# A change to a kernel

A Trainium2 kernel in raw Bass. Each change is traced through the code before it is run; then its result is given, and at the end why.

## The inputs

From the reference program:

~~~python
D_MODEL = 1024
BATCH = 1
SEQ = 512
DEPTH = 1
POOL_WIDTH = D_MODEL // 2
POOL_WINDOWS = (2, 4, 8, 16)
N_POOL_GROUPS = len(POOL_WINDOWS)
POOL_GROUP = POOL_WIDTH // N_POOL_GROUPS
HEAD_DIM = 64
N_HEADS = (D_MODEL // 2) // HEAD_DIM
N_KV = 2
HEADS_PER_KV = N_HEADS // N_KV
Q_WIDTH = N_HEADS * HEAD_DIM
KV_WIDTH = N_KV * HEAD_DIM
CMP_STRIDE = 16
CMP_BLOCK = 2 * CMP_STRIDE
CMP_HIDDEN = 4 * HEAD_DIM
SLC_BLOCK = 64
N_SELECT = 16
WINDOW = 512
Q_BLOCK = SLC_BLOCK
ALIBI_MAX = 8.0
MIX_SIZES = (POOL_WIDTH, Q_WIDTH, KV_WIDTH, KV_WIDTH, KV_WIDTH, KV_WIDTH, KV_WIDTH, KV_WIDTH, 3 * N_HEADS, 2 * D_MODEL)
MIX_IN = sum(MIX_SIZES)
V_SLOTS = (3, 5, 7)
D_FF = 2816
ALPHA = (2.0 * DEPTH) ** 0.25
BETA = (8.0 * DEPTH) ** -0.25
LN_EPS = 1e-5
NEG = -1e30
FORCE = 1e9
kernel_name = 'hybrid_pool_nsa_macaron_block'
~~~

The reference program's inputs, by name, type and shape:

~~~text
x: float32 [1, 512, 1024]
c: float32 [1, 1024]
ln_in_g: float32 [1024]
ln_in_b: float32 [1024]
w_ada: float32 [1, 1024, 9216]
b_ada: float32 [1, 9216]
ffn1_w_in: float32 [1, 1024, 5632]
ffn1_w_out: float32 [1, 2816, 1024]
ln1_g: float32 [1, 1024]
ln1_b: float32 [1, 1024]
w_mix_in: float32 [1, 1024, 3864]
pool_w: float32 [1, 4, 128, 128]
pool_scale: float32 [1, 512]
cmp_pos_k: float32 [1, 32, 64]
cmp_k_w1: float32 [1, 2048, 256]
cmp_k_w2: float32 [1, 256, 64]
cmp_pos_v: float32 [1, 32, 64]
cmp_v_w1: float32 [1, 2048, 256]
cmp_v_w2: float32 [1, 256, 64]
w_branch_a: float32 [1, 512, 1024]
w_branch_b: float32 [1, 512, 1024]
w_mix_out: float32 [1, 1024, 1024]
ln2_g: float32 [1, 1024]
ln2_b: float32 [1, 1024]
ffn2_w_in: float32 [1, 1024, 5632]
ffn2_w_out: float32 [1, 2816, 1024]
ln3_g: float32 [1, 1024]
ln3_b: float32 [1, 1024]
~~~

## The kernel

This version passes the check below. Parts that the changes do not touch are left out, as marked.

~~~python
import math
from contextlib import ExitStack
import numpy as np
import concourse.bass as bass
from concourse import mybir
F32 = mybir.dt.float32
F32R = mybir.dt.float32r
ALU = mybir.AluOpType
ACT = mybir.ActivationFunctionType
AX = mybir.AxisListType
P = 128
D = 1024
T = 512
KT = D // P
TT = T // P
# ... lines 16 to 20 left out
STRIDE = 16
N_CMP = T // STRIDE - 1
# ... lines 23 to 32 left out
IN_PANELS = 2 * FT
OUT_PANELS = 3 * KT
# ... lines 35 to 37 left out
B_FFN1 = 0
B_MIX = B_FFN1 + IN_PANELS + OUT_PANELS
B_BRANCH = B_MIX + len(MIX)
B_MIXOUT = B_BRANCH + 3 * KT
B_FFN2 = B_MIXOUT + KT
N_PANELS = B_FFN2 + IN_PANELS + OUT_PANELS
assert B_MIX % 4 == 0 and B_FFN2 % 4 == 0
C_BADA, C_LNG, C_LNB, C_PSCALE, C_C = 0, 72, 104, 136, 140
N_COLS = 148
# ... lines 47 to 49 left out
PAIR_UNITS = [(j, br) for j in range(HPG) for br in range(2)]
NPU = len(PAIR_UNITS)
TURNS = [(0, (0, 1)), (1, (0, 1)), (2, (0,)), (2, (1,)), (3, (0,)), (3, (1,))]
TURN_BANK = [4, 5, 7]
PT_T = 3 * P
# ... lines 55 to 62 stand in the diff
O_X = SBUF_BASE
O_HHI = O_X + 4 * KT * T
O_HLO = O_HHI + 4 * KT * T
O_RAW = O_HLO + 4 * KT * T
O_WHI = O_RAW + 2 * 4096
O_WLO = O_WHI + 4 * 4096
O_ADARAW = O_WLO + 4 * 4096
O_ACC = O_ADARAW + 3 * 2048
O_SCR = O_ACC + 3 * 4096
O_REGION = O_SCR + 4 * 2048
O_CONST = O_REGION + 2 * FT * 4 * T
def need(eng, sem, value):
    if not isinstance(value, int) or value > 0:
        eng.wait_ge(sem, value)
def build(nc, xT, cols, ada_w, ada1, ffn_in, ffn_out, mix_w, pool_w, branch_w, mixout_w,
          w1, w2, pos, ident_in, dist_in, cbias_in, cmask_in, icnt_in, out):
    with ExitStack() as ctx:
        def at(name, shape, offset, dt=F32):
            return nc.alloc_sbuf_tensor_at(name, shape, dt, offset=offset)
        ctx.enter_context(nc.sbuf_tensor("whole", [P, 53200], F32))
        X = at("X", [P, KT, T], O_X)
        h_hi = at("h_hi", [P, KT, T], O_HHI, F32R)
        h_lo = at("h_lo", [P, KT, T], O_HLO, F32R)
# ... lines 86 to 89 left out
        acc = at("acc", [P, 3, 1024], O_ACC)
        scr = at("scr", [P, 4, T], O_SCR)
        hbuf = at("hbuf", [P, KT, T], O_REGION + 20480)
        act_hi = at("act_hi", [P, FT, T], O_REGION, F32R)
        act_lo = at("act_lo", [P, FT, T], O_REGION + FT * 2048, F32R)
# ... lines 95 to 100 stand in the diff
        vT = at("vT", [P, 2, T], R + 16384)
        w1v = at("w1v", [P, PAIRS, 256], R)
        blocks = at("blocks", [P, 4, PAIRS // 2, 64], R + 20480)
        PT = at("PT", [P, 2, 2, PT_LEN], O_ADARAW)
        Pr = at("Pr", [P, 2, 2, P_LEN], R + 20480)
        pads = at("pads", [P, 4, 528], R + 30720)
        hidden = at("hidden", [P, 4, 64], R + 39168)
        cbias = at("cbias", [P, TT, HEADS, N_CMP], R + 40960)
        PcT = at("PcT", [P, GROUPS, T], R + 40960)
        dist = at("dist", [P, T], R + 45056)
        abias = [at("abias0", [P, 2, T], R + 47104), at("abias1", [P, 2, T], R + 16384)]
        Pc = at("Pc", [P, TT, HEADS, CPAD], R + 51200)
        cmask = at("cmask", [P, TT, CPAD], R + 55296)
        G = at("G", [P, TT, 24], R + 55808)
        nmax = at("nmax", [P, 64], R + 56192)
        psumv = at("psumv", [P, 64], R + 56448)
# ... lines 117 to 127 left out
        ident = at("ident", [P, P], o)
        ones = at("ones", [P, P], o + 512)
        VC = at("VC", [P, P], o + 1024)
        colv = at("colv", [P, N_COLS], o + 1536)
        ada = at("ada", [P, 72], o + 2144)
        mod = at("mod", [P, 6, 8], o + 2432)
        cact = at("cact", [P, 8], o + 2624)
# ... lines 135 to 138 left out
        st = at("st", [P, 8, TT], o + 4352)
        colp = at("colp", [P, 24], o + 4480)
        assert o + 4576 <= 229344
        psum = ctx.enter_context(nc.psum_tensor("psum", [P, 8, T], F32))
        def bank(n, w=T):
            return psum[:, n, 0:w]
        def sem(name):
            return ctx.enter_context(nc.semaphore(name))
        raw_landed = [sem(f"raw_landed{i}") for i in range(2)]
        ada_landed = [sem(f"ada_landed{i}") for i in range(3)]
        ada0_landed = [sem(f"ada0_landed{i}") for i in range(KT)]
        x_landed = [sem(f"x_landed{i}") for i in range(4)]
# ... lines 151 to 160 left out
        ada_acc_start = sem("ada_acc_start")
# ... lines 162 to 165 left out
        s_added = sem("s_added")
        q_added = sem("q_added")
        sq_done = sem("sq_done")
        stats_ready = sem("stats_ready")
        stats_small = sem("stats_small")
# ... lines 171 to 180 stand in the diff
        cmp_turned = sem("cmp_turned")
        cmp_hidden_T = sem("cmp_hidden_T")
        var_done = sem("var_done")
        std_done = sem("std_done")
        mod_ready = sem("mod_ready")
# ... lines 186 to 188 left out
        h_hi_done = sem("h_hi_done")
        h_split = sem("h_split")
        x_scaled = sem("x_scaled")
        z_done = sem("z_done")
# ... lines 193 to 253 left out
        def _(sp):
            def panel(p, src, width=1024, slot=None):
                need(sp, split_done, p - 1)
                sp.dma_start(raw[:, slot, 0:width], src).then_inc(raw_landed[slot], 16)
            def ada_unit(phase, step, q):
# ... lines 259 to 261 left out
                sp.dma_start(ada_raw[:, q % 3, :], ada_w[step, :, col:col + 512]).then_inc(
                    ada_landed[q % 3], 16)
            def feed_forward(n):
# ... lines 265 to 275 left out
                for p in range(7 if n == 1 else 0, 8):
                    panel(base + p, ffn_in[n - 1, p // 2, p % 2, :, :], slot=p % 2)
                step(0, True, False)
                with sp.Fori(1, KT) as it:
                    step(it, True)
                with sp.Fori(KT, FT // 2 - 1) as it:
                    step(it, False)
                ob = base + IN_PANELS
                with sp.Fori(0, 2) as it:
                    for m4 in range(4):
                        off = 0
                        for j, kn in enumerate(OUT_SPLIT):
                            i = 3 * m4 + j
                            panel(ob + 12 * it + i,
                                  ffn_out[n - 1, 4 * it + m4, :, off * P:(off + kn) * P],
                                  width=kn * P, slot=i % 2)
                            off += kn
# ... lines 293 to 304 stand in the diff
                p = B_MIX + i
                if name == "poolw":
                    panel(p, pool_w[:, :], width=512, slot=p % 2)
                else:
                    panel(p, mix_w[k8, :, :], slot=p % 2)
                    k8 += 1
            def branch_panel(i):
                m, j = divmod(i, 3)
                if m < KT:
                    src = branch_w[m, :, :] if j == 2 else mix_w[k8 + 2 * m + j, :, :]
                    panel(B_BRANCH + i, src, slot=(B_BRANCH + i) % 2)
            for i in range(5):
                branch_panel(i)
            sp.wait_ge(o_made, NPU - 1)
# ... lines 319 to 323 left out
            for m in range(KT):
                p = B_MIXOUT + m
                panel(p, mixout_w[m, :, :], slot=p % 2)
            feed_forward(2)
            for i, m in enumerate(LAST_ORDER):
                sp.wait_ge(x_scaled, 8 * 3 + i + 1)
                sp.dma_start(out[m, :, :], X[:, m, :]).then_inc(out_stored, 16)
            sp.wait_ge(out_stored, 16 * KT)
# ... lines 332 to 343 stand in the diff
                                 ALU.subtract).then_inc(split_done, 1)
            def splits(start, end):
                head, tail = -(-start // 4), end // 4
                if head >= tail:
                    for p in range(start, end):
                        split(p, p % 4)
                    return
                for p in range(start, 4 * head):
                    split(p, p % 4)
                with gp.Fori(head, tail) as it:
                    for slot in range(4):
# ... lines 355 to 362 stand in the diff
                if j == 1:
                    gp.wait_ge(v_turned, 2)
                for hd in range(2):
                    gp.tensor_scalar(abias[j % 2][:, hd, :], dist[:, :], 2.0 ** -(HPG * hd + j + 1), None,
                                     ALU.mult).then_inc(bias_made, 1)
            def normalize(u):
                gp.wait_ge(scales_made, 2 * u + 1)
                for t in range(TT - 1):
                    for hd in range(2):
# ... lines 372 to 380 stand in the diff
                    alibi(0)
                    splits(B_MIX + MIX.index("kwin") + 1, B_BRANCH)
                    normalize(0)
                    alibi(1)
                    splits(B_BRANCH, B_BRANCH + 2)
                    for u in range(1, NPU):
                        normalize(u)
                        if u in (4, 6):
                            split(B_BRANCH + u // 2, (B_BRANCH + u // 2) % 4)
# ... lines 390 to 400 stand in the diff
            splits(start, N_PANELS)
            gp.wait_ge(z_done, 8 * 3)
            for m in range(POOL_NORM, KT):
                gp.wait_ge(rows_copied, 2 * 1 + 1)
                gp.tensor_tensor(X[:, m, :], X[:, m, :], scr[:, 2, :], ALU.mult).then_inc(pool_scaled, 1)
                gp.wait_ge(rows_copied, 2 * 1 + 2)
                gp.wait_ge(pool_scaled, m - POOL_NORM + 1)
                gp.tensor_tensor(X[:, m, :], X[:, m, :], scr[:, 3, :], ALU.subtract).then_inc(xhat_pool, 1)
        @block.tensor
        def _(pe):
# ... lines 411 to 415 left out
            def panel_over_h(p, wslot, b, h_wait=None):
                pe.wait_ge(split_done, p + 1)
                for k in range(KT):
                    if h_wait is not None:
                        pe.wait_ge(h_split, h_wait + k + 1)
                    ins = product(bank(b), wslot, k, h_hi[:, k, :], h_lo[:, k, :], k == 0, k == KT - 1)
                ins.then_inc(panels_used, 1)
            def turn_modulation(s, b, taken):
                need(pe, ada_taken, taken)
                for m in range(8):
# ... lines 426 to 450 stand in the diff
                def chunk(it, c2, b):
                    c = 2 * it + c2
                    need(pe, hidden_made, cb + c - 1 if b == 2 * c2 else 0)
# ... lines 454 to 466 stand in the diff
                    ins = product(bank(m), (i // 8) % 4, i % 8, h_hi[:, k, :], h_lo[:, k, :], k == 0, k == KT - 1)
                    if i % 8 == 7:
                        ins.then_inc(panels_used, 1)
                chunk(1, 1, 6)
# ... lines 471 to 477 left out
                def out_tiles(it):
                    for m4 in range(4):
# ... lines 480 to 482 left out
                        if not isinstance(it, int) or m >= 2:
                            pe.wait_ge(z_done, zb + m - 1)
                        k = 0
                        for j, kn in enumerate(OUT_SPLIT):
# ... lines 487 to 490 left out
                            for kk in range(kn):
                                ins = product(bank(4 + m4 % 2), i % 4, kk, act_hi[:, k, :],
                                              act_lo[:, k, :], k == 0, k == FT - 1)
                                k += 1
                            ins.then_inc(panels_used, 1)
                out_tiles(0)
                out_tiles(1)
# ... lines 498 to 505 stand in the diff
                n = MIX8.index(name)
                b = n % 2
                if n in (2, 3):
                    pe.wait_ge(kv_blocks, 4 * (n - 1))
# ... lines 510 to 518 left out
            for kv in range(2):
                for i in range(PAIRS):
                    half = i // 8
# ... lines 522 to 696 left out
            for m in range(KT):
# ... lines 698 to 700 left out
                if m >= 2:
                    pe.wait_ge(z_done, 8 + m - 1)
# ... lines 703 to 713 left out
        def _(act):
            chain = [0]
            def link(ins):
                chain[0] += 1
                ins.then_inc(act_chain, 1)
                act.wait_ge(act_chain, chain[0])
            def split(p, slot, filled):
                act.wait_ge(raw_landed[slot % 2], 16 * filled)
                need(act, panels_used, p - 3)
                act.activation(w_hi[:, slot, :], raw[:, slot % 2, :], ACT.Copy).then_inc(split_hi, 1)
            todo = [0]
            def split_before(used):
                while todo[0] < min(used + 3, N_PANELS):
                    p = todo[0]
                    split(p, p % 4, p // 2 + 1)
                    todo[0] += 1
            def wait_used(used):
# ... lines 731 to 751 stand in the diff
                    def make_h(m):
                        act.wait_ge(xhat_done, 8 * L + m + 1)
                        if L == 0:
                            act.wait_ge(first_mod, m + 1)
                        act.activation(hbuf[:, m, :], X[:, m, :], ACT.Identity,
                                       bias=mod[:, 1, m:m + 1], scale=mod[:, 0, m:m + 1]).then_inc(h_made, 1)
                    if L:
# ... lines 759 to 767 stand in the diff
                        act.wait_ge(h_made, 8 * L + m + 1)
# ... lines 769 to 774 stand in the diff
                    if L == 3 and m >= POOL_NORM:
                        act.wait_ge(xhat_pool, m - POOL_NORM + 1)
                    else:
                        act.wait_ge(xhat_done, 8 * L + m + 1)
                    act.activation(X[:, m, :], X[:, m, :], ACT.Identity,
                                   bias=mod[:, 3, m:m + 1], scale=mod[:, 2, m:m + 1]).then_inc(x_scaled, 1)
            def feed_forward(n):
                base, cb = in_base(n), chunk_base(n)
                def chunk(it, c2, b=None):
                    c = 2 * it + c2
                    if not (isinstance(c, int) and c == 0):
                        act.wait_ge(hidden_made, cb + c)
                        act.activation(act_hi[:, c - 1, :] if isinstance(c, int) else
                                       act_hi[:, bass.ds(c - 1, 1), :].rearrange("p o t -> p (o t)"),
                                       scr[:, 1 - c2, :], ACT.Copy).then_inc(act_hi_done, 1)
# ... lines 790 to 804 left out
                split(p, p % 4, p // 2 + 1)
                act.wait_ge(panels_used, base + 7)
                chunk(1, 1, 6)
                split(p + 1, (p + 1) % 4, (p + 1) // 2 + 1)
# ... lines 809 to 811 left out
                todo[0] = base + IN_PANELS + 3
                act.wait_ge(hidden_made, cb + FT)
                act.activation(act_hi[:, FT - 1, :], scr[:, (FT - 1) % 2, :], ACT.Copy).then_inc(act_hi_done, 1)
            act.dma_start(colv[:, :], cols[:, :]).then_inc(cols_landed, 16)
            act.dma_start(ident[:, :], ident_in[:, :]).then_inc(const_landed, 16)
            act.dma_start(posv[:, :, :], pos[:, :, :]).then_inc(const_landed, 16)
            act.dma_start(w2s[:, :, :, :], w2[:, :, :, :]).then_inc(const_landed, 16)
            act.dma_start(icnt[:, :, :], icnt_in[:, :, :]).then_inc(const_landed, 16)
            act.wait_ge(cols_landed, 16)
# ... lines 821 to 828 stand in the diff
            for m in range(KT):
                split_before(B_FFN1 + IN_PANELS + 3 * m + 3)
                square(1, m)
            act.wait_ge(panels_used, B_MIX)
# ... lines 833 to 838 left out
            def taken(name):
                return B_MIX + MIX.index(name) + 1
            def k8_bank(name):
                return MIX8.index(name) % 2
            for g in range(4):
# ... lines 844 to 848 left out
                act.activation(pads[:, g % 2, 16:528], bank(k8_bank(f"u{g}")), ACT.Copy).then_inc(act_evac, 1)
                if g >= 1:
                    act.wait_ge(pool_delta, g + 1)
                    act.activation(pool_hi[:, g - 1, :], pads[:, 2 + (g - 1) % 2, 16:528],
                                   ACT.Copy).then_inc(pool_hi_done, 1)
            act.wait_ge(pool_delta, 5)
            act.activation(pool_hi[:, 3, :], pads[:, 3, 16:528], ACT.Copy).then_inc(pool_hi_done, 1)
# ... lines 856 to 858 left out
            act.activation(sq, hb, ACT.Square).then_inc(cmp_sq, 1)
# ... lines 860 to 862 left out
            act.activation(vT[:, 0, :], bank(k8_bank("gate")), ACT.Tanh, scale=0.5).then_inc(act_evac, 1)
            wait_used(taken("q0"))
            act.activation(qT[:, 0, :], bank(k8_bank("q0")), ACT.Copy, scale=HEAD ** -0.5).then_inc(act_evac, 1)
            for j in range(1, 4):
                wait_used(taken(f"q{j}"))
                act.activation(qT[:, j, :], bank(k8_bank(f"q{j}")), ACT.Copy, scale=HEAD ** -0.5).then_inc(act_evac, 1)
            act.wait_ge(cmp_shifted, 1)
            act.activation(Pc[:, :, :, 0:N_CMP], Pc[:, :, :, 0:N_CMP], ACT.Exp).then_inc(cmp_exp, 1)
            for br, name in enumerate(("kslc", "kwin")):
                wait_used(taken(name))
                act.activation(kT[:, br, :], bank(k8_bank(name)), ACT.Copy).then_inc(act_evac, 1)
# ... lines 874 to 880 left out
            def take_turned(u, i):
# ... lines 882 to 888 left out
                act.activation(dst, src, ACT.Copy).then_inc(turned_act, 1)
            def take_heads(j):
                act.wait_ge(o_made, 2 * j + 2)
                act.activation(o_hi[:, j, :], bank(O_BANK), ACT.Copy).then_inc(o_hi_done, 1)
            for t in range(TT):
                exps(0, t)
            for v, name in enumerate(("vslc", "vwin")):
                wait_used(taken(name))
                act.activation(vT[:, v, :], bank(k8_bank(name)), ACT.Copy).then_inc(act_evac, 1)
            for g in range(4):
                act.wait_ge(pool_mixed, g + 1) if g < 3 else act.wait_ge(panels_used, taken("poolw"))
                act.activation(pool_hi[:, g, :], bank(4 + g), ACT.Copy,
                               scale=colv[:, C_PSCALE + g:C_PSCALE + g + 1]).then_inc(poolout_hi, 1)
# ... lines 902 to 916 left out
            for m in range(KT):
                b = 4 * (m % 2)
                for q in range(2):
# ... lines 920 to 922 left out
                    act.activation(tab[:, m % 2, q, :], bank(b + q), ACT.Tanh, scale=0.5).then_inc(br_tanh, 1)
# ... lines 924 to 926 left out
                act.activation(mixed_hi[:, m, :], tab[:, m % 2, 0, :], ACT.Copy).then_inc(br_hi, 1)
            act.preload_act_table(ACT.Sqrt)
            for m in range(KT):
                split_before(B_MIXOUT + m + 1)
                square(2, m)
# ... lines 932 to 934 left out
            for m in range(KT):
                split_before(B_FFN2 + IN_PANELS + 3 * m + 3)
                square(3, m)
            norm(3)
        @block.vector
        def _(dve):
            chain = [0]
            def link(ins):
                chain[0] += 1
                ins.then_inc(dve_chain, 1)
                dve.wait_ge(dve_chain, chain[0])
            def sums(L, m):
# ... lines 947 to 957 stand in the diff
                if m == 0:
# ... lines 959 to 965 stand in the diff
                for i in range(2):
                    ins = dve.tensor_reduce(colp[:, 4 * i:4 * i + 4],
                                            bank(b + i).rearrange("p (m c) -> p m c", c=P), AX.X, ALU.add)
                link(ins)
                dve.tensor_tensor(ada[:, 8 * chunk:8 * chunk + 8], colp[:, 0:8],
                                  colv[:, C_BADA + 8 * chunk:C_BADA + 8 * chunk + 8],
                                  ALU.add).then_inc(ada_taken, 1)
            def norm_columns(L):
                g = colv[:, C_LNG + 8 * L:C_LNG + 8 * L + 8]
                b = colv[:, C_LNB + 8 * L:C_LNB + 8 * L + 8]
                if L < 3:
                    sh = ada[:, 24 * L:24 * L + 8]
                    sc = ada[:, 24 * L + 8:24 * L + 16]
                    link(dve.tensor_scalar(mod[:, 5, :], sc, 1.0, None, ALU.add))
                    dve.tensor_tensor(mod[:, 0, :], mod[:, 5, :], g, ALU.mult)
                    link(dve.tensor_tensor(mod[:, 1, :], mod[:, 5, :], b, ALU.mult))
                    dve.tensor_scalar(mod[:, 2, :], g, ALPHA, None, ALU.mult)
                    dve.tensor_scalar(mod[:, 3, :], b, ALPHA, None, ALU.mult)
                    dve.tensor_tensor(mod[:, 1, :], mod[:, 1, :], sh, ALU.add).then_inc(mod_ready, 1)
                else:
# ... lines 986 to 1012 stand in the diff
                                      ALU.mult).then_inc(rows_made, 1)
            def normalize_tile(L, m):
                if m < (POOL_NORM if L == 3 else KT):
                    if L in (1, 2):
                        dve.wait_ge(rows_ready, 2 * L + 1)
                    else:
                        dve.wait_ge(rows_copied, 2 * (L // 3) + 1)
                    dve.tensor_tensor(X[:, m, :], X[:, m, :], bank(6) if L in (1, 2) else scr[:, 2, :],
                                      ALU.mult).then_inc(scaled, 1)
                if m >= 1:
                    if L in (1, 2):
                        dve.wait_ge(rows_ready, 2 * L + 2)
                    else:
                        dve.wait_ge(rows_copied, 2 * (L // 3) + 2)
                    dve.wait_ge(scaled, 8 * L + m)
                    dve.tensor_tensor(X[:, m - 1, :], X[:, m - 1, :], bank(7) if L in (1, 2) else scr[:, 3, :],
                                      ALU.subtract).then_inc(xhat_done, 1)
# ... lines 1030 to 1032 left out
            def ada_unit(phase, step, q):
# ... lines 1034 to 1042 left out
                else:
                    dve.wait_ge(ada_used, u - N_ADA[phase] + 1)
                    dve.scalar_tensor_tensor(a, ada_raw[:, q % 3, :], sc, a, ALU.mult, ALU.add).then_inc(ada_used, 1)
            def feed_forward(n):
                base, cb = in_base(n), chunk_base(n)
                def lo(c, b):
# ... lines 1049 to 1054 left out
                    dve.tensor_tensor(lo_, scr[:, b, :], hi.bitcast(F32), ALU.subtract).then_inc(act_split, 1)
                def chunk(it, c2, with_ada, b=None):
# ... lines 1057 to 1060 left out
                    b0 = 2 * c2 if b is None else b
                    dve.scalar_tensor_tensor(scr[:, c2, :], scr[:, c2, :], 1.0, bank(b0),
                                             ALU.add, ALU.mult).then_inc(gated, 1)
# ... lines 1064 to 1069 left out
                    dve.tensor_tensor(scr[:, c2, :], scr[:, c2, :], bank(b0 + 1), ALU.mult).then_inc(hidden_made, 1)
# ... lines 1071 to 1081 left out
            def residual(L, gate_chunk, factor, used):
# ... lines 1083 to 1085 left out
                for m in range(KT):
# ... lines 1087 to 1091 left out
                    if m == 0:
                        dve.wait_ge(ada_taken, cols0 + 1)
                        link(dve.tensor_scalar(mod[:, 4, :], ada[:, 8 * gate_chunk:8 * gate_chunk + 8], factor,
# ... lines 1095 to 1099 left out
                    dve.wait_ge(panels_used, used(m))
                    dve.wait_ge(x_scaled, 8 * (L - 1) + m + 1)
                    dve.scalar_tensor_tensor(X[:, m, :], bank(y_bank + m % 2), mod[:, 4, m:m + 1], X[:, m, :],
                                             ALU.mult, ALU.add).then_inc(z_done, 1)
                    sums(L, m)
# ... lines 1105 to 1147 stand in the diff
            norm(1)
            norm_tiles(1)
            def taken(name):
                return B_MIX + MIX.index(name) + 1
            dve.wait_ge(h_split, 16)
# ... lines 1153 to 1156 left out
            for kv, name in enumerate(("kc", "vc")):
                dve.wait_ge(panels_used, taken(name))
                for half in range(2):
                    for r in range(2):
                        for g in range(GROUPS):
                            src = psum[64 * g:64 * g + 64, kv, r:T:2].rearrange("p (n i) -> p i n", i=8)
# ... lines 1163 to 1168 left out
            for g, w in enumerate(WINDOWS):
# ... lines 1170 to 1186 left out
                dve.tensor_tensor(s[:, 16:32], head, u[:, 16:32], ALU.subtract).then_inc(pool_delta, 1)
                if g >= 1:
                    dve.wait_ge(pool_hi_done, g)
                    dve.tensor_tensor(pool_lo[:, g - 1, :], pads[:, 2 + (g - 1) % 2, 16:528],
                                      pool_hi[:, g - 1, :].bitcast(F32), ALU.subtract).then_inc(pool_split, 1)
            dve.wait_ge(pool_hi_done, 4)
            dve.tensor_tensor(pool_lo[:, 3, :], pads[:, 3, 16:528],
                              pool_hi[:, 3, :].bitcast(F32), ALU.subtract).then_inc(pool_split, 1)
# ... lines 1195 to 1201 left out
            dve.scalar_tensor_tensor(scr[0:CROWS, 0, :], sq, 1.0, hb, ALU.add, ALU.mult).then_inc(cmp_act, 1)
# ... lines 1203 to 1215 left out
            dve.tensor_scalar(G[:, :, :], gt, 0.5, 0.5, ALU.mult, ALU.add).then_inc(gates_taken, 1)
# ... lines 1217 to 1282 left out
            def take_heads(j):
                dve.wait_ge(o_hi_done, j + 1)
                dve.tensor_tensor(o_lo[:, j, :], bank(O_BANK), o_hi[:, j, :].bitcast(F32),
                                  ALU.subtract).then_inc(o_split, 1)
# ... lines 1287 to 1290 left out
            for v in range(2):
                dve.wait_ge(v_turned, v + 1)
                dve.tensor_copy(V[:, v, :, :].rearrange("p t c -> p (t c)"), bank(2 + v)).then_inc(v_taken, 1)
            for g in range(4):
                dve.wait_ge(poolout_hi, g + 1)
                dve.scalar_tensor_tensor(pool_lo[:, g, :], bank(4 + g), colv[:, C_PSCALE + g:C_PSCALE + g + 1],
                                         pool_hi[:, g, :].bitcast(F32), ALU.mult, ALU.subtract).then_inc(poolout_split, 1)
            for g in range(GROUPS):
                dve.wait_ge(cmp_PT, g + 1)
                dve.tensor_copy(PcT[:, g, :], bank(4 + g)).then_inc(cmp_PT_taken, 1)
# ... lines 1301 to 1319 left out
            def mixed_lo_part(m):
                dve.wait_ge(br_hi, m + 1)
                dve.tensor_tensor(mixed_lo[:, m, :], tab[:, m % 2, 0, :], mixed_hi[:, m, :].bitcast(F32),
                                  ALU.subtract).then_inc(br_split, 1)
            for m in range(KT):
# ... lines 1325 to 1328 left out
                for q in range(2):
                    dve.wait_ge(br_tanh, 2 * m + q + 1)
                    dve.scalar_tensor_tensor(tab[:, m % 2, q, :], tab[:, m % 2, q, :], 1.0, bank(b + 2 + q),
                                             ALU.add, ALU.mult).then_inc(br_gated, 1)
                dve.wait_ge(br_gated, 2 * m + 2)
                dve.tensor_tensor(tab[:, m % 2, 0, :], tab[:, m % 2, 0, :], tab[:, m % 2, 1, :],
                                  ALU.add).then_inc(br_mixed, 1)
# ... lines 1336 to 1347 left out
def _constants():
# ... lines 1349 to 1352 left out
    end = np.arange(N_CMP) * STRIDE + 2 * STRIDE - 1
# ... lines 1354 to 1363 left out
def _mixer_columns():
    q0, kv0, g0 = 512, 1024, 1792
    br0 = g0 + 24
    at = {f"u{g}": np.arange(P) + P * g for g in range(4)}
# ... lines 1368 to 1370 left out
        at[n] = np.arange(P) + kv0 + P * i
# ... lines 1372 to 1376 left out
def kernel(**inputs):
# ... lines 1378 to 1390 left out
    def ffn_in(w):
# ... lines 1392 to 1410 left out
    ins = {}
    for name in arrays:
        arrays[name] = np.ascontiguousarray(arrays[name])
        ins[name] = nc.dram_tensor(f"in_{name}", arrays[name].shape, F32, kind="ExternalInput").ap()
# ... lines 1415 to 1420 left out
~~~

## The check

Each version is built for the chip and then run in the instruction-level simulator with its race detector on. The run must end, and the outputs must be finite and agree with the reference within bounds. A version can fail by a data race, a semaphore race, a deadlock, NaN or inf, wrong values, a read of memory that it has not written, or a refusal by the build. The simulator fills memory that was never written with NaN and refuses most reads of bytes that still belong to an earlier tile.

## Change 1, to the kernel above

~~~diff
--- before.py
+++ after.py
@@ -55,8 +55,10 @@
 PT_LEN = 13 * P
 O_BANK = 6
 FIRST = 6
-FIRST_LOADS = [[0, 1], [], [2], [3], [], [4], [5], [6]]
+FIRST_LOADS = [("a", 0), ("p", 0), ("p", 1), ("a", 1), ("a", 2), ("a", 3), ("p", 2), ("a", 4), ("a", 5), ("p", 3),
+               ("a", 6), ("a", 7), ("p", 4), ("p", 5), ("p", 6)]
 FIRST_SPLITS = [[2], [3], [], [4], [5], [], [6], []]
+AHEAD = 4
 POOL_NORM = 5
 LAST_ORDER = [0, 1, 5, 2, 3, 6, 4, 7]
 SBUF_BASE = 16512
@@ -95,6 +97,11 @@
         ada_first = [at(f"ada_first{k}", [P, KT, 2 * P], O_REGION + (8192 * k if k < 2 else 20480 + 8192 * k))
                      for k in range(KT)]
         R = O_REGION
+        cpad = at("cpad", [P, KT, 32], R + 86016)
+        arow = at("arow", [P, 2, 2 * P], R + 87040)
+        sqsum = at("sqsum", [P, T], R + 16384)
+        pick = at("pick", [P, 2], R + 89088)
+        first_b = at("first_b", [P, 8], R + 89600)
         qT = at("qT", [P, 4, T], R)
         kT = at("kT", [P, 2, T], R + 8192)
         V = at("V", [P, 2, TT, P], R + 12288)
@@ -171,10 +178,14 @@
         rows_made = sem("rows_made")
         rows_ready = sem("rows_ready")
         rows_copied = sem("rows_copied")
-        first_step = sem("first_step")
-        first_acc = sem("first_acc")
+        pick_made = sem("pick_made")
+        cpad_made = sem("cpad_made")
+        x_summed = sem("x_summed")
+        x_sums_taken = sem("x_sums_taken")
+        x_stats = sem("x_stats")
+        first_rows = sem("first_rows")
+        first_rows_taken = sem("first_rows_taken")
         first_cols = sem("first_cols")
-        first_summed = sem("first_summed")
         first_mod = sem("first_mod")
         xhat_pool = sem("xhat_pool")
         pool_scaled = sem("pool_scaled")
@@ -293,12 +304,11 @@
             for i in range(4):
                 sp.dma_start(X[:, 2 * i:2 * i + 2, :], xT[:, 2 * i:2 * i + 2, :]).then_inc(
                     x_landed[i], 16)
-            sp.dma_start(ada_first[0][:, :, :], ada1[0, :, :, :]).then_inc(ada0_landed[0], 16)
-            for k in range(KT):
-                for p in FIRST_LOADS[k]:
-                    panel(p, ffn_in[0, p // 2, p % 2, :, :], slot=p % 2)
-                if k:
-                    sp.dma_start(ada_first[k][:, :, :], ada1[k, :, :, :]).then_inc(ada0_landed[k], 16)
+            for kind, i in FIRST_LOADS:
+                if kind == "p":
+                    panel(i, ffn_in[0, i // 2, i % 2, :, :], slot=i % 2)
+                else:
+                    sp.dma_start(ada_first[i][:, :, :], ada1[i, :, :, :]).then_inc(ada0_landed[i], 16)
             feed_forward(1)
             k8 = 0
             for i, name in enumerate(MIX):
@@ -332,12 +342,11 @@
         @block.gpsimd
         def _(gp):
             gp.memset(ones[:, :], 1.0).then_inc(memset_done, 1)
-            for m in range(1, KT):
-                if m % 2 == 0 or m == 1:
-                    gp.wait_ge(x_landed[m // 2], 16)
-                need(gp, s_added, m - 1)
-                a = X[:, 0, :] if m == 1 else scr[:, 0, :]
-                gp.tensor_tensor(scr[:, 0, :], a, X[:, m, :], ALU.add).then_inc(s_added, 1)
+            gp.memset(cpad[:, :, :], 0.0).then_inc(memset_done, 1)
+            gp.memset(pick[:, :], 0.0).then_inc(pick_made, 1)
+            gp.wait_ge(pick_made, 1)
+            for q in range(4):
+                gp.memset(pick[32 * q:32 * q + 1, q // 2:q // 2 + 1], 1.0 / D).then_inc(pick_made, 1)
             def split(p, slot):
                 gp.wait_ge(split_hi, p + 1)
                 gp.tensor_tensor(w_lo[:, slot, :], raw[:, slot % 2, :], w_hi[:, slot, :].bitcast(F32),
@@ -355,8 +364,6 @@
                         split(4 * it + slot, slot)
                 for p in range(4 * tail, end):
                     split(p, p % 4)
-            split(0, 0)
-            split(1, 1)
             def alibi(j):
                 if j >= 2:
                     gp.wait_ge(shifted, 16 * (j - 1))
@@ -372,9 +379,9 @@
                         n = 8 * u + 2 * t + hd
                         pr = Pr[:, u % 2, hd, P_OFF[t]:P_OFF[t] + P * (t + 1)]
                         gp.tensor_scalar(pr, pr, pscl[:, n:n + 1], None, ALU.mult).then_inc(probs_pool, 1)
-            for L, end in enumerate((B_FFN1, B_MIX, B_FFN2)):
+            for L, end in ((1, B_MIX), (2, B_FFN2)):
                 if L == 1:
-                    splits(start, end + 3)
+                    splits(0, end + 3)
                 if L == 2:
                     splits(start, B_MIX + MIX.index("kwin") + 1)
                     gp.wait_ge(mixc_landed, 16 * 5)
@@ -390,11 +397,8 @@
                         if u % 2 and u // 2 + 2 < HPG:
                             alibi(u // 2 + 2)
                     splits(B_BRANCH + 4, end + 3)
-                start = end + 3 if L else 7
+                start = end + 3
                 for m in range(KT):
-                    if L == 0:
-                        for p in FIRST_SPLITS[m]:
-                            split(p, p % 4)
                     gp.wait_ge(h_hi_done, 8 * L + m + 1)
                     gp.tensor_tensor(h_lo[:, m, :], hbuf[:, m, :], h_hi[:, m, :].bitcast(F32),
                                      ALU.subtract).then_inc(h_split, 1)
@@ -426,25 +430,55 @@
                     ins = pe.transpose(psum[:, b + m // 4, (m % 4) * P:(m % 4) * P + P],
                                        acc[:, s, m * P:(m + 1) * P], ident[:, :])
                 ins.then_inc(ada_cols, 1)
-            def turn_first(k):
-                pe.wait_ge(first_acc, 2 * (k + 1))
+            def first_modulation(k):
+                half = 2 * P * (k % 2)
+                pe.wait_ge(ada0_landed[k], 16)
                 if k == 0:
-                    pe.wait_ge(rows_copied, 2)
+                    pe.wait_ge(cpad_made, 1)
                 if k >= 2:
-                    pe.wait_ge(first_summed, k - 1)
-                for q in range(4):
-                    ins = pe.transpose(psum[:, 6 + k % 2, q * P:(q + 1) * P],
-                                       acc[:, k % 2, q * P:(q + 1) * P], ident[:, :])
+                    pe.wait_ge(first_rows_taken, k - 1)
+                for r in range(KT):
+                    q = r % 4
+                    ins = pe.matmul(psum[32 * q:32 * q + 32, 6, half:half + 2 * P], cpad[:, r, :],
+                                    ada_first[k][:, r, :], start=(r < 4), stop=(r >= 4))
+                ins.then_inc(first_rows, 1)
+                pe.wait_ge(first_rows_taken, k + 1)
+                for i in range(2):
+                    ins = pe.matmul(psum[:, 7, 4 * k + 2 * i:4 * k + 2 * i + 2], arow[:, k % 2, P * i:P * i + P],
+                                    ones[:, 0:2], start=True, stop=True)
                 ins.then_inc(first_cols, 1)
+            def first_norm():
+                for m in range(KT):
+                    if m % 2 == 0:
+                        pe.wait_ge(x_landed[m // 2], 16)
+                    q = 32 * (m % 2)
+                    pe.matmul(psum[q:q + 32, 0, :], ones[:, 0:32], X[:, m, :], start=(m < 2), stop=(m >= 6))
+                    pe.wait_ge(sq_done, m + 1)
+                    ins = pe.matmul(psum[64 + q:96 + q, 0, :], ones[:, 0:32], hbuf[:, m, :],
+                                    start=(m < 2), stop=(m >= 6))
+                ins.then_inc(x_summed, 1)
+                pe.wait_ge(pick_made, 5)
+                pe.wait_ge(x_sums_taken, 1)
+                for t in range(TT):
+                    ins = pe.matmul(psum[:, 1, 2 * t:2 * t + 2], sqsum[:, t * P:(t + 1) * P], pick[:, :],
+                                    start=True, stop=True)
+                ins.then_inc(x_stats, 1)
+            def first_norm_rows():
+                for i, row in enumerate((5, 7)):
+                    pe.wait_ge(stats_small, i + 1)
+                    for t in range(TT):
+                        ins = pe.matmul(psum[:, 2 + i, t * P:(t + 1) * P], st[:, row, t:t + 1].broadcast_to([P, P]),
+                                        ident[:, :], start=True, stop=True)
+                    ins.then_inc(rows_ready, 1)
             def norm_stats(L):
                 for i, added in enumerate((s_added, q_added)):
-                    pe.wait_ge(added, 7 * (L + 1))
+                    pe.wait_ge(added, 7 * L)
                     for t in range(TT):
                         ins = pe.transpose(psum[:, 6 + i, t * P:(t + 1) * P],
                                            scr[:, i, t * P:(t + 1) * P], ident[:, :])
                     ins.then_inc(stats_ready, 1)
                 for i in range(2):
-                    pe.wait_ge(rows_made, 2 * L + i + 1)
+                    pe.wait_ge(rows_made, 2 * L - 1 + i)
                     pe.matmul(bank(6 + i), ones[:, :], scr[:, i, :], start=True, stop=True).then_inc(rows_ready, 1)
             def feed_forward(n):
                 base, cb = in_base(n), chunk_base(n)
@@ -454,13 +488,11 @@
                     for gu in range(2):
                         panel_over_h(base + 2 * c + gu, 2 * c2 + gu, b + gu)
                 h0 = 0 if n == 1 else 16
-                if n == 1:
-                    turn_first(0)
                 for i in range(FIRST * KT):
                     k, m = divmod(i, FIRST)
                     if m == 0:
-                        if n == 1 and k + 1 < KT:
-                            turn_first(k + 1)
+                        if n == 1 and k and k - 1 + AHEAD < KT:
+                            first_modulation(k - 1 + AHEAD)
                         pe.wait_ge(h_split, h0 + k + 1)
                     if i % 8 == 0:
                         pe.wait_ge(split_done, base + i // 8 + 1)
@@ -498,8 +530,13 @@
                 pe.wait_ge(ada_taken, ada0 + N_ADA[n] // 2)
                 norm_stats(1 if n == 1 else 3)
             pe.wait_ge(memset_done, 1)
+            first_norm()
+            first_modulation(0)
+            first_modulation(1)
             pe.wait_ge(const_landed, 16 * 4)
-            norm_stats(0)
+            first_norm_rows()
+            for k in range(2, AHEAD):
+                first_modulation(k)
             feed_forward(1)
             pidx = {name: B_MIX + i for i, name in enumerate(MIX)}
             def k8_panel(name, h_wait=None):
@@ -731,21 +768,30 @@
                 split_before(used)
                 act.wait_ge(panels_used, used)
             def square(L, m):
-                if L == 0:
-                    if m % 2 == 0:
-                        act.wait_ge(x_landed[m // 2], 16)
-                else:
-                    act.wait_ge(z_done, 8 * (L - 1) + m + 1)
+                act.wait_ge(z_done, 8 * (L - 1) + m + 1)
                 if m >= 2:
-                    act.wait_ge(q_added, 7 * L + max(m - 2, 1))
+                    act.wait_ge(q_added, 7 * (L - 1) + max(m - 2, 1))
                 act.activation(scr[:, 2 + m % 2, :], X[:, m, :], ACT.Square).then_inc(sq_done, 1)
+            def first_row(k):
+                act.wait_ge(first_rows, k + 1)
+                if k >= 2:
+                    act.wait_ge(first_cols, k - 1)
+                act.activation(arow[:, k % 2, :], psum[:, 6, 2 * P * (k % 2):2 * P * (k % 2) + 2 * P],
+                               ACT.Copy).then_inc(first_rows_taken, 1)
             def norm(L):
                 act.wait_ge(var_done, L + 1)
                 act.activation(st[:, 4, :], st[:, 3, :], ACT.Sqrt).then_inc(std_done, 1)
+                if L == 0:
+                    split_before(-1)
+                    first_row(0)
+                    first_row(1)
                 if L in (0, 3):
                     for i in range(2):
                         act.wait_ge(rows_ready, 2 * L + i + 1)
-                        act.activation(scr[:, 2 + i, :], bank(6 + i), ACT.Copy).then_inc(rows_copied, 1)
+                        act.activation(scr[:, 2 + i, :], bank((6 if L else 2) + i), ACT.Copy).then_inc(rows_copied, 1)
+                if L == 0:
+                    for k in range(2, AHEAD):
+                        first_row(k)
                 if L:
                     act.wait_ge(mod_ready, L + 1)
                 if L < 3:
@@ -759,9 +805,8 @@
                         make_h(0)
                     for m in range(KT):
                         if L == 0:
-                            for p in FIRST_SPLITS[m]:
-                                split(p, p % 4, p // 2 + 1)
-                                todo[0] += 1
+                            if m and m - 1 + AHEAD < KT:
+                                first_row(m - 1 + AHEAD)
                             make_h(m)
                         elif m and m + 1 < KT:
                             make_h(m + 1)
@@ -769,6 +814,10 @@
                         act.activation(h_hi[:, m, :], hbuf[:, m, :], ACT.Copy).then_inc(h_hi_done, 1)
                         if L and m == 0:
                             make_h(1)
+                        if L == 0:
+                            for p in FIRST_SPLITS[m]:
+                                split(p, p % 4, p // 2 + 1)
+                                todo[0] += 1
                 if L == 0:
                     act.wait_ge(mod_ready, 1)
                 for m in range(KT) if L < 3 else LAST_ORDER:
@@ -821,8 +870,9 @@
             act.activation(cact[:, :], colv[:, C_C:C_C + 8], ACT.Tanh, scale=0.5).then_inc(c_tanh, 1)
             act.preload_act_table(ACT.Sqrt)
             for m in range(KT):
-                square(0, m)
-            split_before(-1)
+                if m % 2 == 0:
+                    act.wait_ge(x_landed[m // 2], 16)
+                act.activation(hbuf[:, m, :], X[:, m, :], ACT.Square).then_inc(sq_done, 1)
             norm(0)
             feed_forward(1)
             act.preload_act_table(ACT.Sqrt)
@@ -947,11 +997,8 @@
                 if m == 0:
                     return
                 if m > 1:
-                    dve.wait_ge(s_added, 7 * L + m - 1)
-                elif L:
-                    dve.wait_ge(z_done, 8 * (L - 1) + m + 1)
-                if L and m > 1:
-                    dve.wait_ge(z_done, 8 * (L - 1) + m + 1)
+                    dve.wait_ge(s_added, 7 * (L - 1) + m - 1)
+                dve.wait_ge(z_done, 8 * (L - 1) + m + 1)
                 a = X[:, 0, :] if m == 1 else scr[:, 0, :]
                 dve.tensor_tensor(scr[:, 0, :], a, X[:, m, :], ALU.add).then_inc(s_added, 1)
             def squares(L, m):
@@ -959,7 +1006,7 @@
                     return
                 dve.wait_ge(sq_done, 8 * L + m + 1)
                 if m > 1:
-                    dve.wait_ge(q_added, 7 * L + m - 1)
+                    dve.wait_ge(q_added, 7 * (L - 1) + m - 1)
                 a = scr[:, 2, :] if m == 1 else scr[:, 1, :]
                 dve.tensor_tensor(scr[:, 1, :], a, scr[:, 2 + m % 2, :], ALU.add).then_inc(q_added, 1)
             def modulation(b, chunk):
@@ -986,27 +1033,35 @@
                     dve.tensor_scalar(mod[:, 2, :], g, 1.0, None, ALU.mult)
                     dve.tensor_scalar(mod[:, 3, :], b, 1.0, None, ALU.mult).then_inc(mod_ready, 1)
             def norm(L):
-                for i in range(2):
-                    dve.wait_ge(stats_ready, 2 * L + i + 1)
-                    ins = dve.tensor_reduce(st[:, 6 * i, :], bank(6 + i).rearrange("p (t c) -> p t c", c=P),
-                                            AX.X, ALU.add)
-                    if i == 0:
+                if L == 0:
+                    dve.wait_ge(x_stats, 1)
+                    link(dve.tensor_copy(st[:, 0:2, :].rearrange("p i t -> p t i"),
+                                         psum[:, 1, 0:2 * TT].rearrange("p (t i) -> p t i", i=2)))
+                    link(dve.tensor_tensor(st[:, 2, :], st[:, 0, :], st[:, 0, :], ALU.mult))
+                    link(dve.tensor_tensor(st[:, 3, :], st[:, 1, :], st[:, 2, :], ALU.subtract))
+                else:
+                    for i in range(2):
+                        dve.wait_ge(stats_ready, 2 * L - 1 + i)
+                        ins = dve.tensor_reduce(st[:, 6 * i, :], bank(6 + i).rearrange("p (t c) -> p t c", c=P),
+                                                AX.X, ALU.add)
+                        if i == 0:
+                            link(ins)
+                            ins = dve.tensor_scalar(st[:, 0, :], st[:, 0, :], 1.0 / D, None, ALU.mult)
                         link(ins)
-                        ins = dve.tensor_scalar(st[:, 1, :], st[:, 0, :], 1.0 / D, None, ALU.mult)
-                    link(ins)
-                link(dve.tensor_tensor(st[:, 2, :], st[:, 1, :], st[:, 1, :], ALU.mult))
-                link(dve.scalar_tensor_tensor(st[:, 3, :], st[:, 6, :], 1.0 / D, st[:, 2, :], ALU.mult, ALU.subtract))
+                    link(dve.tensor_tensor(st[:, 2, :], st[:, 0, :], st[:, 0, :], ALU.mult))
+                    link(dve.scalar_tensor_tensor(st[:, 3, :], st[:, 6, :], 1.0 / D, st[:, 2, :], ALU.mult, ALU.subtract))
                 dve.tensor_scalar(st[:, 3, :], st[:, 3, :], 0.0, EPS, ALU.max, ALU.add).then_inc(var_done, 1)
                 dve.wait_ge(std_done, L + 1)
                 link(dve.reciprocal(st[:, 5, :], st[:, 4, :]))
                 link(dve.tensor_tensor(st[:, 6, :], st[:, 5, :], st[:, 5, :], ALU.mult))
                 link(dve.tensor_tensor(st[:, 6, :], st[:, 6, :], st[:, 3, :], ALU.mult))
                 link(dve.tensor_scalar(st[:, 6, :], st[:, 6, :], -0.5, 1.5, ALU.mult, ALU.add))
-                link(dve.tensor_tensor(st[:, 5, :], st[:, 5, :], st[:, 6, :], ALU.mult))
-                dve.tensor_tensor(st[:, 7, :], st[:, 1, :], st[:, 5, :], ALU.mult).then_inc(stats_small, 1)
-                for i, row in enumerate((5, 7)):
+                dve.tensor_tensor(st[:, 5, :], st[:, 5, :], st[:, 6, :], ALU.mult).then_inc(stats_small, 1)
+                dve.wait_ge(stats_small, 2 * L + 1)
+                dve.tensor_tensor(st[:, 7, :], st[:, 0, :], st[:, 5, :], ALU.mult).then_inc(stats_small, 1)
+                for i, row in enumerate((5, 7)) if L else ():
                     if i:
-                        dve.wait_ge(stats_small, L + 1)
+                        dve.wait_ge(stats_small, 2 * L + 2)
                     dve.tensor_tensor(scr[:, i, :].rearrange("p (t c) -> p t c", c=P),
                                       ident[:, :].rearrange("p (o c) -> p o c", o=1).broadcast_to([P, TT, P]),
                                       st[:, row, :].rearrange("p (t o) -> p t o", o=1).broadcast_to([P, TT, P]),
@@ -1105,43 +1160,36 @@
                 squares(L, KT - 1)
             dve.wait_ge(c_tanh, 1)
             link(dve.scalar_tensor_tensor(cact[:, :], cact[:, :], 1.0, colv[:, C_C:C_C + 8], ALU.add, ALU.mult))
-            dve.tensor_scalar(cact[:, :], cact[:, :], 0.5, None, ALU.mult).then_inc(ada_acc_start, 1)
-            for m in range(KT):
-                squares(0, m)
+            link(dve.tensor_scalar(cact[:, :], cact[:, :], 0.5, None, ALU.mult))
+            dve.wait_ge(memset_done, 2)
+            dve.tensor_copy(cpad[:, :, 0:1], cact[:, :].rearrange("p (r o) -> p r o", o=1)).then_inc(cpad_made, 1)
             g0, b0 = colv[:, C_LNG:C_LNG + 8], colv[:, C_LNB:C_LNB + 8]
+            link(dve.tensor_scalar(first_b[:, :], colv[:, C_BADA + 8:C_BADA + 16], 1.0, None, ALU.add))
             dve.tensor_scalar(mod[:, 2, :], g0, ALPHA, None, ALU.mult)
             dve.tensor_scalar(mod[:, 3, :], b0, ALPHA, None, ALU.mult).then_inc(mod_ready, 1)
-            def first_sums(k):
-                dve.wait_ge(ada0_landed[k], 16)
-                if k >= 2:
-                    dve.wait_ge(first_cols, k - 1)
-                for r in range(KT):
-                    a = acc[:, k % 2, (r % 2) * 2 * P:(r % 2) * 2 * P + 2 * P]
-                    w = ada_first[k][:, r, :]
-                    if r < 2:
-                        ins = dve.tensor_scalar(a, w, cact[:, r:r + 1], None, ALU.mult)
-                    else:
-                        dve.wait_ge(first_step, (KT - 2) * k + r - 1)
-                        ins = dve.scalar_tensor_tensor(a, w, cact[:, r:r + 1], a, ALU.mult, ALU.add)
-                    ins.then_inc(first_step if r < KT - 2 else first_acc, 1)
+            dve.wait_ge(x_summed, 1)
+            dve.tensor_copy(sqsum[:, :], bank(0)).then_inc(x_sums_taken, 1)
             def first_columns(k):
                 dve.wait_ge(first_cols, k + 1)
-                dve.tensor_reduce(colp[:, 0:2], bank(6 + k % 2).rearrange("p (a s c) -> p s a c", a=2, s=2),
-                                  AX.XY, ALU.add).then_inc(first_summed, 1)
-                dve.wait_ge(first_summed, k + 1)
-                link(dve.tensor_tensor(ada[:, k:16:8], colp[:, 0:2], colv[:, C_BADA + k:C_BADA + 16:8], ALU.add))
-                link(dve.tensor_scalar(mod[:, 5, k:k + 1], ada[:, 8 + k:9 + k], 1.0, None, ALU.add))
-                dve.tensor_tensor(mod[:, 0, k:k + 1], mod[:, 5, k:k + 1], g0[:, k:k + 1], ALU.mult)
-                dve.scalar_tensor_tensor(mod[:, 1, k:k + 1], b0[:, k:k + 1], mod[:, 5, k:k + 1], ada[:, k:k + 1],
-                                         ALU.mult, ALU.add).then_inc(first_mod, 1)
+                shift_, scale_ = psum[:, 7, 4 * k:4 * k + 1], psum[:, 7, 4 * k + 2:4 * k + 3]
+                link(dve.scalar_tensor_tensor(mod[:, 5, k:k + 1], scale_, first_b[:, k:k + 1], b0[:, k:k + 1],
+                                              ALU.add, ALU.mult))
+                dve.scalar_tensor_tensor(mod[:, 0, k:k + 1], scale_, first_b[:, k:k + 1], g0[:, k:k + 1],
+                                         ALU.add, ALU.mult)
+                dve.scalar_tensor_tensor(mod[:, 1, k:k + 1], shift_, colv[:, C_BADA + k:C_BADA + k + 1],
+                                         mod[:, 5, k:k + 1], ALU.add, ALU.add).then_inc(first_mod, 1)
+            def first_low(k):
+                dve.wait_ge(h_hi_done, k + 1)
+                dve.tensor_tensor(h_lo[:, k, :], hbuf[:, k, :], h_hi[:, k, :].bitcast(F32),
+                                  ALU.subtract).then_inc(h_split, 1)
             norm(0)
-            first_sums(0)
+            first_columns(0)
             normalize_tile(0, 0)
             for k in range(KT):
                 normalize_tile(0, k + 1)
-                first_columns(k)
                 if k + 1 < KT:
-                    first_sums(k + 1)
+                    first_columns(k + 1)
+                first_low(k)
             feed_forward(1)
             ob1 = B_FFN1 + IN_PANELS
             residual(1, 2, 0.25, lambda m: ob1 + 3 * m + 3)
~~~

### Trace

1. Inventory, in diff order.
- Constants: `FIRST_LOADS` becomes 15 tagged loads and `AHEAD = 4`.
- SBUF: `cpad`, `arow`, `sqsum`, `pick` and `first_b` are added inside the region.
- Semaphores: `first_step`, `first_acc` and `first_summed` go; eight new names arrive.
- SP: load order only.
- Pool: the X sums, `split(0,0)`, `split(1,1)` and the L=0 `h_lo` loop go. Memsets of `cpad` and `pick` arrive, and `splits(0, end + 3)`.
- PE: `first_modulation` (banks 6, 7), `first_norm` (banks 0, 1), `first_norm_rows` (banks 2, 3), and shifted counts in `norm_stats`.
- ACT: `first_row`, squares into `hbuf`, row copies from banks 2 and 3.
- DVE: shifted counts, a new `norm(0)`, new `first_columns`, `first_low`, and no `ada_acc_start` increment.

2. Space. The region is 2·22·2048 = 90112 bytes. `ada_first[7]` starts at 20480+57344 = 77824 and ends at 86016. `cpad` is 1024 bytes, 86016 to 87040. `arow` is 2048, ending at 89088. `pick` ends at 89096, and `first_b` spans 89600 to 89632. `sqsum` spans 16384 to 18432, between `ada_first[1]` and `hbuf` at 20480. Nothing live overlaps; `act_hi` and `act_lo` are written only after the hidden tiles, which need all eight h tiles.

3. Are the statistics right? In `first_norm`, X products use partitions 0 and 32, squares 64 and 96. Each quadrant has its own `start` (m=0 or 1) and adds m=2,4,6 or 3,5,7. TensorE's `first_mm` clears bank × quadrant, so the four groups do not disturb each other. `pick` holds 1/D at rows 0, 32 (column 0) and 64, 96 (column 1), giving mean and mean square. DVE copies bank 0 after `x_summed`, and PE waits for `x_sums_taken`. `pick_made` reaches 1+4 = 5. The first make_h overwrites `hbuf` only after `var_done`, hence after `x_stats`. Values hold.

4. The row matmuls use lhsT `st[:, row, t:t+1].broadcast_to([P, P])` and `ident`, so out[i,j] = st[j]. `stats_small` gives 1 and 2 for L=0, and `2 * L + 1`, `2 * L + 2` match later. Bank 2 is read by ACT while PE writes bank 3, a different bank.

5. Shifted counts for L=1: `s_added` and `q_added` start at 0 and reach 7, matching `7 * L`. `stats_ready` and `rows_made` wait for 1 and 2. `rows_ready` had 2 from L=0, so `2 * L + 1` = 3 fits. `sq_done` still gets 8 at L=0. Mean now lives in `st[:, 0, :]` throughout. The counts agree.

6. Can the start-up deadlock? ACT: squares, `var_done` 1, `split_before(-1)` splits 0 and 1, then `first_row(0)`, `first_row(1)`. PE supplies `first_rows` right after `x_stats`. SP's p2 needs `split_done` 1, supplied by Pool after ACT's split 0. a1 to a3 precede p2, so `first_modulation(2)` and `(3)` have data. At PE k=1, `first_modulation(4)` needs a4 (behind p2) and `first_rows_taken` 5, from ACT m=1 before `make_h(1)`. PE reached k=1 through `h_split` 1, from DVE `first_low(0)`, which needs `h_hi_done` 1 and `first_cols` 2. At k=4, `first_modulation(7)` needs `first_row(7)` at ACT m=4, and PE's k=3 needed `h_split` 4. DVE at k=3 needs `first_cols` 5 before `first_low(3)`, already given at PE k=1. Panel 4 is split at m=3 with `panels_used` 1, reached at i=7. No cycle in the printed lines.

7. `ada_acc_start` loses its printed increment. Any wait on it would be in left-out lines such as 1034 to 1042. The old `first_sums` read `cact` with no wait on it. Nothing can be concluded from the unseen lines; this stays a residual risk.

8. Removed waits: Pool's `x_landed` waits went with its sums. DVE reads X after `rows_copied`, which follows PE's waits on all four `x_landed`. `cact` is linked before `cpad`, and `memset_done` 2 covers the zero fill. `h_split` moves to DVE for 1 to 8; Pool's next increments need `h_hi_done` 9, after the first layer. Ordered.

9. Bank 6 handoff. `first_modulation(k)` writes a 256-column half in four quadrants; r=0..3 start, r=4..7 add. PE then executes `pe.wait_ge(first_rows_taken, k + 1)` before anything else, so ACT's read of bank 6 finishes before the next write there. `arow` slot k%2 is reused after `first_cols` k-1. The multiplication by `ones[:, 0:2]` sums rows 32q; the other 31 rows per quadrant are zero from `cpad`. This handoff is bank-safe.

10. Bank 7. PE writes `psum[:, 7, 4 * k + 2 * i:...]` for every k, all on the same bank and all 128 partitions. DVE's `first_columns(k)` reads `psum[:, 7, 4 * k]` and `4 * k + 2` after `first_cols` k+1. What stops PE's columns for k+1 or k+2 during that read? For these k, PE's waits in `first_modulation` are `ada0_landed[k]` and `first_rows_taken`; outside it PE also waits for `const_landed`, `stats_small` and, in the loop, `h_split` and `split_done`. `first_rows_taken` comes from ACT, not DVE.

11. By hand. PE issues k=0 and k=1, then the rows, then k=2. DVE reads k=0 after `stats_small` 2 and k=1 after `rows_copied` 2 plus tile work. PE's k=2 and k=3 column matmuls need only `first_rows_taken` 3 and 4, which ACT supplies right after the same row copies. `first_columns(1)` is unordered against columns 8..11 and 12..15 of bank 7. Later, `first_columns(4)` can run while PE, past `h_split` 2, writes k=5. The removed `first_summed` wait, with alternating banks `6 + k % 2`, formerly kept these apart.

12. Do disjoint columns excuse it? The Trainium skill's PSUM page says that two engines on the same bank × 32-partition quadrant collide even at disjoint columns, and asks for semaphores by bank. So step 11 is a PSUM bank conflict. Bytes themselves never overlap: 4k to 4k+3 are private to each k.

13. Operand rules: each DVE instruction in `first_columns` has one PSUM tensor input. PE output starts at 0/32/64/96. Pool touches only SBUF. These are legal.

14. Weighing. Values, counts and progress come out sound in the printed lines. The only fault found is bank 7: PE writes against DVE reads, with no semaphore from DVE that holds PE's next column write behind the read. Bytes are disjoint, so the failure depends on the bank being the unit of conflict, which leaves a real chance of a pass. The forecast is a race on PSUM bank 7.

Verdict before the run: it fails with a data race (chance of passing: 47 in 100).

### Result

The version failed with a data race.

~~~text
PsumBankConflict: PSUM bank conflict (core 0): PE WRITE(psum) and the earlier DVE READ(psum) both use PSUM bank 7, partitions 0-31, and nothing orders them: the earlier instruction is DVE instruction #20 and engine PE is only synchronized with DVE instructions through #11.
Prior Instruction I-6132 : DVE TensorScalarPtr out=[dt.float32@mod_109_set+8:[[48, 128], [1, 1]]] in=[dt.float32@psum_set+3584:[[4096, 128], [1, 1]], dt.float32@colv_107_set:[[148, 128], [1, 1]], dt.float32@mod_109_set+40:[[48, 128], [1, 1]]] op0=AluOpType.add reverse0=False op1=AluOpType.add reverse1=False apply_transpose=False is_tensor_scalar_addr=False is_scalar_tensor_tensor=True is_tensor_tensor_scan=False negate_second_output=False  update:S[first_mod]++1
Current Instruction I-1201 :  PE Matmult wait:S[first_rows_taken]>=2 out=[dt.float32@psum_set+3588:[[4096, 128], [1, 2]]] in=[dt.float32@ones_105_set:[[128, 128], [1, 2]], dt.float32@arow_70_set+256:[[512, 128], [1, 128]]] start_tensor_calc=True stop_tensor_calc=True tile_size=(128, 128) tile_position=(0, 0) 
~~~

## Trying a fix

Steps 10 and 11 found it. The message's psum+3584 is DVE's `shift_` read of bank 7 at k=0; psum+3588 is PE's column matmul for k=1, gated only by `first_rows_taken` 2. PE must wait for `first_mod` k before writing column pair k.

~~~diff
--- before.py
+++ after.py
@@ -444,4 +444,5 @@
                 ins.then_inc(first_rows, 1)
                 pe.wait_ge(first_rows_taken, k + 1)
+                need(pe, first_mod, k)
                 for i in range(2):
                     ins = pe.matmul(psum[:, 7, 4 * k + 2 * i:4 * k + 2 * i + 2], arow[:, k % 2, P * i:P * i + P],
~~~

`first_mod` k follows both bank 7 reads of `first_columns(k-1)`, so no later write meets them. The new risk is a deadlock. The wait stands after the row matmuls, so ACT's `first_row(j)` can still run; `first_columns(j-1)` needs at most `h_hi_done` j-2, which ACT gives after that row, and `first_cols` j, already given. Any left-out wait on `ada_acc_start` remains the main risk. Chance of passing: 83 in 100.

The patched version passed the check.

The pass confirms that the order closes the conflict, that the wait before the column matmuls brings no deadlock, and that no other check fails; the patched version was not run on a chip. It cures the fault. "both bank 7 reads" miscounts: three instructions of `first_columns` read bank 7, two through `scale_` and one through `shift_`, and `first_mod` is raised by the last of them. PE's column matmuls for k can no longer overlap `first_columns(k-1)`, and `first_norm_rows` now waits behind `first_columns(0)`.

## Why change 1 failed

Two engines need an order per PSUM bank × quadrant, even at disjoint columns; the message and the Trainium skill's PSUM page agree on this. Before the change, column results alternated between banks 6 and 7, and `first_summed` carried DVE's finished read back to PE before a bank was written again.

A chip would be exposed too: the page measures `PSUM_COLLISION`, status 1004 and wrong read data when such accesses coincide (this kernel not run on one).

The trace in hindsight. The forecast was right. Steps 10 to 12 decided it: bank 7 for every k, `first_rows_taken` coming "from ACT, not DVE", and conflict by bank rather than byte. Step 1 is false in "eight new names arrive": the diff adds seven, `pick_made`, `cpad_made`, `x_summed`, `x_sums_taken`, `x_stats`, `first_rows` and `first_rows_taken`. Step 11 worked out k=1 against k=2 and 3, and k=4 against k=5; the reported pair is the k=0 read against the k=1 write, covered only by step 10's general "k+1". The result settles step 14's doubt whether disjoint bytes excuse a shared bank. Step 7 rested on left-out lines and named no fault; the patched version passed with those lines unchanged. No second fault was named, and none showed.

To carry over. When small per-iteration results are packed into one PSUM bank, check that each read by another engine is ordered, directly or through other engines' semaphores, before the matmul engine's next write to the same bank and quadrant, even where the columns are disjoint.
